# A change to a kernel

A Trainium2 kernel in Tile. Each change is traced through the code before it is run; then its result is given, and at the end why.

## The inputs

From the reference program:

~~~python
D_MODEL = 1024
BATCH = 1
SEQ = 2048
DEPTH = 1
HEAD_DIM = D_MODEL // 16
ATTN_HEADS = 6
ATTN_WIDTH = ATTN_HEADS * HEAD_DIM
ATTN_PATTERNS = ((128, 1), (512, 4), (2048, 16))
HEADS_PER_PATTERN = ATTN_HEADS // len(ATTN_PATTERNS)
CONV_GROUPS = 4
CONV_WIDTH = CONV_GROUPS * HEAD_DIM
CONV_TAPS = 31
LRU_HEADS = 6
LRU_WIDTH = LRU_HEADS * HEAD_DIM
LRU_CONV_TAPS = 4
LRU_C = 8.0
MIX_WIDTH = ATTN_WIDTH + CONV_WIDTH + LRU_WIDTH
D_FF = 4 * D_MODEL
RMS_EPS = 1e-6
LN_EPS = 1e-5
Q0 = 0
K0 = Q0 + ATTN_WIDTH
V0 = K0 + ATTN_WIDTH
CA0 = V0 + ATTN_WIDTH
CG0 = CA0 + CONV_WIDTH
LG0 = CG0 + CONV_WIDTH
LX0 = LG0 + LRU_WIDTH
IN_COLS = LX0 + LRU_WIDTH
kernel_name = "hymba_style_conv_dilattn_rglru_block"
_drawn_inputs = setup_inputs
def setup_inputs(seed: int = 0) -> dict:
    key = jax.random.key(seed)
    ks = jax.random.split(key, 20)
    n = jax.random.normal
    f32 = jnp.float32
    x = n(ks[0], (BATCH, SEQ, D_MODEL), f32)
    norm1_g = 1.0 + 0.02 * n(ks[1], (DEPTH, D_MODEL), f32)
    w_in = n(ks[2], (DEPTH, D_MODEL, IN_COLS), f32) * D_MODEL ** -0.5
    conv_dw_w = n(ks[3], (DEPTH, CONV_TAPS, CONV_WIDTH), f32) * CONV_TAPS ** -0.5
    conv_dw_b = 0.02 * n(ks[4], (DEPTH, CONV_WIDTH), f32)
    conv_ln_g = 1.0 + 0.02 * n(ks[5], (DEPTH, CONV_WIDTH), f32)
    conv_ln_b = 0.02 * n(ks[6], (DEPTH, CONV_WIDTH), f32)
    lru_conv_w = n(ks[7], (DEPTH, LRU_CONV_TAPS, LRU_WIDTH), f32) * LRU_CONV_TAPS ** -0.5
    lru_conv_b = 0.02 * n(ks[8], (DEPTH, LRU_WIDTH), f32)
    blk = LRU_WIDTH // LRU_HEADS
    lru_wa = n(ks[9], (DEPTH, LRU_HEADS, blk, blk), f32) * blk ** -0.5
    lru_ba = 0.02 * n(ks[10], (DEPTH, LRU_WIDTH), f32)
    lru_wx = n(ks[11], (DEPTH, LRU_HEADS, blk, blk), f32) * blk ** -0.5
    lru_bx = 0.02 * n(ks[12], (DEPTH, LRU_WIDTH), f32)
    a_c = jax.random.uniform(ks[13], (DEPTH, LRU_WIDTH), f32, 0.9, 0.999)
    a0 = a_c ** (1.0 / LRU_C)
    lru_lambda = jnp.log(a0) - jnp.log1p(-a0)
    w_out = n(ks[14], (DEPTH, MIX_WIDTH, D_MODEL), f32) * MIX_WIDTH ** -0.5
    norm2_g = 1.0 + 0.02 * n(ks[15], (DEPTH, D_MODEL), f32)
    w_up = n(ks[16], (DEPTH, D_MODEL, D_FF), f32) * D_MODEL ** -0.5
    w_down = n(ks[17], (DEPTH, D_FF, D_MODEL), f32) * D_FF ** -0.5
    final_g = 1.0 + 0.02 * n(ks[18], (D_MODEL,), f32)
    return {"x": x, "norm1_g": norm1_g, "w_in": w_in, "conv_dw_w": conv_dw_w, "conv_dw_b": conv_dw_b,
            "conv_ln_g": conv_ln_g, "conv_ln_b": conv_ln_b, "lru_conv_w": lru_conv_w, "lru_conv_b": lru_conv_b,
            "lru_wa": lru_wa, "lru_ba": lru_ba, "lru_wx": lru_wx, "lru_bx": lru_bx, "lru_lambda": lru_lambda,
            "w_out": w_out, "norm2_g": norm2_g, "w_up": w_up, "w_down": w_down, "final_g": final_g}
def setup_inputs(seed=0):
    import zlib
    import numpy as np
    out = dict(_drawn_inputs(seed))
    spreads = {}
    factors = {'norm1_g': 5.126,
     'conv_dw_b': 31.836,
     'conv_ln_g': 59.464,
     'conv_ln_b': 64.0,
     'lru_ba': 21.866,
     'lru_bx': 43.41,
     'norm2_g': 10.456,
     'final_g': 25.334,
     'lru_conv_b': 5.156}
    for name, (base, spread) in spreads.items():
        noise = np.random.default_rng([zlib.crc32(name.encode()), seed]).standard_normal(out[name].shape)
        drawn = base * np.exp(spread * noise) if base else spread * noise
        out[name] = __import__('jax').numpy.asarray(drawn.astype(out[name].dtype))
    for name, factor in factors.items():
        out[name] = (out[name] * factor).astype(out[name].dtype)
    return out
~~~

## The kernel

This version passes the check below. Parts that the changes do not touch are left out, as marked.

~~~python
import numpy as np
import concourse.bass as bass
import concourse.tile as tile
from concourse import mybir
F32 = mybir.dt.float32
F32R = mybir.dt.float32r
AF = mybir.ActivationFunctionType
OP = mybir.AluOpType
PSUM = bass.MemoryType.PSUM
P = 128
D = 1024
S = 2048
HS = 1024
NB = 512
KT = D // P
F = 4096
HD = 64
KH = KT // 2
TCKW = {"schedule_with_timeline_sim": False}
FT = F // P
NSET = FT // 2
MEAN = 256.0 / D
RMS_EPS = 1e-6
LN_EPS = 1e-5
TAPS = 31
LTAPS = 4
PATTERNS = ((128, 1), (512, 4), (2048, 16))
MASK = -1.0e30
LOW = -10_000_000
Q_T, K_T, V_T, CA_T, CG_T, LG_T, LX_T = 0, 3, 6, 9, 11, 13, 16
MIX_ORDER = [3, 4, 5, 6, 7, 0, 1, 2]
COLUMN_ORDER = ([11, 9, 12, 10, 0, 3, -1, 1, 4, 2, 5, 16, 13, 17, 14, 18, 15],
                [11, 9, 12, 10, 0, 3, 1, 4, 2, 5, 16, 13, 17, -1, 14, 18, 15])
VW = 3 * P
A11, A12, A22, S1, S2, S3, S4, A21 = range(8)
OUT_SHARE, UP_SHARE, DOWN_SHARE = 0.7, 1.0, 1.0
SCORES_AFTER = {4: (5, 0)}
T_AT = ((2, 3), (16, 17), (8, 9), (10, 11), (12, 13), (14, 15))
S_AT = ((0, 1), (4, 5), (6, 7), (18, 19), (20, 21), (22, 23))
PRODUCTS = (1, 2, 7, 6, 4, 5, 3)
MOVING = {1: A11, 2: A12, 7: S3, 6: S2, 4: A22, 5: S1, 3: S4}
VEC = {}
_n = 0
for _name, _w in (("norm1_g", KT), ("norm2_g", KT), ("final_g", KT), ("conv_dw_w", 2 * TAPS), ("conv_dw_b", 2),
                  ("conv_ln_g", 2), ("conv_ln_b", 2), ("lru_conv_w", 3 * LTAPS), ("lru_conv_b", 3),
                  ("lru_ba", 3), ("lru_bx", 3), ("lru_lambda", 3)):
    VEC[_name] = (_n, _w)
    _n += _w
VEC_N = _n
CONST_N = 6 * 256 + P
def shape_constants():
    c = np.zeros((P, CONST_N), np.float32)
    slopes = (2.0 ** (-8.0 * np.arange(1, 7) / 6)).astype(np.float32)
    i = np.arange(P)[:, None]
    j = np.arange(P)[None, :]
    for g, (window, dil) in enumerate(PATTERNS):
        if g < 2:
            prev, prev_ok = i + P - j, (i + P - j) <= window // dil
            own, own_ok = i - j, (i - j) >= 0
        else:
            same = (i // 64) == (j // 64)
            prev, prev_ok = 64 + (i % 64) - (j % 64), same
            own, own_ok = (i % 64) - (j % 64), same & ((i % 64) >= (j % 64))
        for h in range(2):
            s = slopes[2 * g + h]
            for n, (dist, ok) in enumerate(((prev, prev_ok), (own, own_ok))):
                bias = -s * (dil * dist).astype(np.float32)
                at = (2 * g + h) * 256 + n * P
                c[:, at:at + P] = np.where(ok, bias, np.float32(MASK))
    c[:, 6 * 256:] = np.eye(P, dtype=np.float32)
    return c
def body(tc, xt, w_in, w_v, w_out, w_up, w_down, vecs, lru_wa, lru_wx, consts, g_row, out, out_rows):
    nc = tc.nc
    pools = {}
    def pool(name, bufs, space=None, **kw):
        if space is not None:
            kw["space"] = space
        cm = tc.tile_pool(name=name, bufs=bufs, **kw)
        pools[name] = cm
        return cm.__enter__()
    def close(*names):
        for name in names:
            pools.pop(name).__exit__(None, None, None)
# ... lines 84 to 86 left out
    pool("edge", 1, side="right").tile([P, 8], F32, name="edge")
# ... lines 88 to 90 left out
    rounded = [(xa if i < 6 else xb).tile([P, 4 * HS], F32R, name=f"rounded{i}") for i in range(7)]
# ... lines 92 to 95 left out
    def X(i):
        return rounded[i // 4][:, i % 4 * HS:(i % 4 + 1) * HS]
    def ring(tiles):
        at = [0]
        def take():
            at[0] += 1
            return tiles[(at[0] - 1) % len(tiles)]
        return take
    slot = ring([X(i) for i in range(24)])
    wide_ring = ring([X(24 + i // 2)[:, i % 2 * NB:(i % 2 + 1) * NB] for i in range(8)])
    tmp_tile = ring([fp.tile([P, NB], F32, name=f"tmp{i}") for i in range(3)])
    raw_tile = ring([fp.tile([P, NB], F32, name=f"raw{i}") for i in range(5)])
    row_tile = ring([fp.tile([P, HS], F32, name=f"row{i}") for i in range(2)])
    def z_tile():
        return zp.tile([P, HS], F32, name="z", tag="Z")
    def wide_tile():
        return wp.tile([P, HS + 32], F32, name="wide", tag="W")
    def work(h):
        return wide_tile() if h == 0 else mtile()
    def mtile():
        return mp.tile([P, 544], F32, name="m", tag="M")
    def work_pair(h):
        if h == 0:
            t = wp.tile([P, HS + 32], F32R, name="wr", tag="W")
            return t[:, :NB], t[:, NB:HS]
        return tuple(mp.tile([P, 544], F32R, name="mr", tag="M")[:, :NB] for _ in range(2))
    taken = [0]
    def main_bank():
        taken[0] += 1
        return pm.tile([P, NB], F32, name="mm", tag="mm")
    def mix_bank():
        return px.tile([P, NB], F32, name="mb", tag="mb")
    def conv_bank():
        return pc.tile([P, NB], F32, name="cb", tag="cb")
    def low():
        return tc.high_priority(offset=LOW)
    def first():
        return tc.high_priority()
    zscr = tc.dram_tile([6, P, S], F32, name="zscr")
# ... lines 135 to 147 left out
    yscr = tc.dram_tile([KH, P, S], F32, name="yscr")
    gates_w = tc.dram_tile([3, P, 4 * P], F32, name="gates_w")
    cscr = tc.dram_tile([P, HS], F32, name="cscr")
    ident = cst.tile([P, P], F32, name="ident")
    ones_d = cst.tile([P, P], F32, name="ones_d")
    ones_cr = cst.tile([P, P], F32R, name="ones_cr")
    vec = cst.tile([P, VEC_N], F32, name="vec")
    nc.scalar.dma_start(vec, vecs)
    nc.gpsimd.memset(ones_d, 1.0 / D)
    nc.scalar.activation(ones_cr, ones_d, AF.Copy, scale=D / 256.0)
# ... lines 158 to 160 left out
    nc.vector.tensor_copy(warm[:, :NB].rearrange("p (j n) -> p j n", j=4), fill.unsqueeze(1).to_broadcast([P, 4, P]))
    warm_bank = conv_bank()
    for _ in range(9):
        nc.tensor.matmul(warm_bank, warm[:, :P], warm[:, :NB], start=True, stop=True)
    eps_r = cst.tile([P, 1], F32, name="eps_r")
    nc.gpsimd.memset(eps_r, RMS_EPS)
    eps_l = cst.tile([P, 1], F32, name="eps_l")
    nc.gpsimd.memset(eps_l, LN_EPS)
    rcol = [cst.tile([P, HS // P], F32, name=f"rcol{h}") for h in range(2)]
    root = cst.tile([P, 16], F32, name="root")
    first_sums = root[:, 8:12]
    splus = cst.tile([P, 16], F32, name="splus")
    stat = [cst.tile([P, 96], F32, name=f"stat{h}") for h in range(2)]
    ncol = [cst.tile([P, 48], F32, name=f"ncol{h}") for h in range(2)]
    def v(name, i=0, n=1):
        at = VEC[name][0] + i
        return vec[:, at:at + n]
    def setup():
        for m, w in enumerate((lru_wa, lru_wx)):
            raw = wide_tile()[:, :3 * P]
            nc.gpsimd.memset(raw, 0.0)
            for t in range(3):
                for j in range(2):
                    nc.sync.dma_start(raw[j * HD:(j + 1) * HD, t * P + j * HD:t * P + (j + 1) * HD], w[2 * t + j])
            gh, gl = X(22)[:, m * 3 * P:(m + 1) * 3 * P], X(23)[:, m * 3 * P:(m + 1) * 3 * P]
            split(raw, gh, gl)
            for part, a in ((m, gh), (2 + m, gl)):
                nc.sync.dma_start(gates_w.rearrange("t p n -> p t n")[:, :, part * P:(part + 1) * P],
                                  a.bitcast(F32).rearrange("p (t n) -> p t n", t=3))
        zero = cst.tile([P, 32], F32, name="zero")
# ... lines 191 to 213 left out
        for i in nc.cur_bb.bb.instructions[mark:]:
            if i.engine in late:
                tc.add_manual_dep(i, late[i.engine].name, mybir.DependencyInfo(
                    mybir.DependencyClass.NoSync, mybir.DependencyReason.DATA), reason="late")
    def split(raw, h, l, scale=None):
        if scale is None:
            nc.scalar.copy(h, raw)
            nc.vector.tensor_sub(l, raw, h.bitcast(F32))
        else:
            nc.scalar.activation(h, raw, AF.Copy, scale=scale)
            nc.vector.scalar_tensor_tensor(l, raw, scale, h.bitcast(F32), op0=OP.mult, op1=OP.subtract)
    def load_w(src, rest=None):
# ... lines 226 to 228 left out
        if rest is None:
            nc.sync.dma_start(raw, src)
            split(raw, h, l)
            return h, l
        def part(c, cast):
            nc.sync.dma_start(raw[:, c], src[:, c])
            cast(h[:, c], raw[:, c])
            nc.vector.tensor_sub(l[:, c], raw[:, c], h[:, c].bitcast(F32))
        part(slice(0, P), nc.vector.tensor_copy)
        rest.append(lambda: part(slice(P, n), nc.scalar.copy))
        return h, l
    def products(banks, w, n, a, first_, last_):
# ... lines 241 to 243 left out
        for b, bank in enumerate(banks):
            cols = slice(b * NB, (b + 1) * NB)
            nc.tensor.matmul(bank, wh[:, sl], ah[:, cols], start=first_, stop=False)
        for b, bank in enumerate(banks):
            cols = slice(b * NB, (b + 1) * NB)
            nc.tensor.matmul(bank, wh[:, sl], al[:, cols], start=False, stop=False)
        for b, bank in enumerate(banks):
            cols = slice(b * NB, (b + 1) * NB)
            nc.tensor.matmul(bank, wl[:, sl], ah[:, cols], start=False, stop=last_)
    def sum_squares(sq, k, blk, src):
        cols = slice(blk * NB, (blk + 1) * NB)
        if k == 0:
            nc.scalar.activation(sq[:, cols], src, AF.Square)
        else:
            t = tmp_tile()
            if last_square[0] is None or k < 3:
                last_square[0] = nc.scalar.activation(t, src, AF.Square)
            else:
                nc.scalar.activation(t, src, AF.Square)
            nc.vector.tensor_add(sq[:, cols], sq[:, cols], t)
    def total(bank, ones, pair):
        h, l = pair
        with first():
            nc.tensor.matmul(bank, ones, h, start=True, stop=False)
            nc.tensor.matmul(bank, ones, l, start=False, stop=True)
    def quarter_mean(bank, pair):
        nc.tensor.matmul(bank, ones_cr, pair[0], start=True, stop=False)
        nc.tensor.matmul(bank, ones_cr, pair[1], start=False, stop=True)
# ... lines 272 to 318 left out
    def inproj(h, after=None):
# ... lines 320 to 347 left out
        def norm():
            for blk in range(2):
                cols = slice(blk * NB, (blk + 1) * NB)
                pair = [X((8 if h else 16) + i)[:, cols] for i in range(2)]
                split(sq[:, cols], *pair)
                bank = main_bank() if h else (mix_bank, conv_bank)[blk]()
                with first():
                    quarter_mean(bank, pair)
                    nc.scalar.activation(r1[:, cols], bank, AF.Sqrt, bias=eps_r, scale=MEAN)
                    nc.vector.reciprocal(r1[:, cols], r1[:, cols])
        gates = {}
        tok = slice(h * HS, (h + 1) * HS)
        ptok = slice(32 + h * HS, 32 + (h + 1) * HS)
        def evac(t, banks):
            z = z_tile()
            for b, bank in enumerate(banks):
                cols = slice(b * NB, (b + 1) * NB)
                r = r1[:, cols]
                zc = z[:, cols]
                if t < CA_T:
# ... lines 368 to 373 left out
                    elif g == 2:
                        zc = z.rearrange("p (r s) -> p s r", r=16)[:, b * 32:(b + 1) * 32, :]
                        src = bank.rearrange("p (s r) -> p s r", r=16)
                        r = r.rearrange("p (s r) -> p s r", r=16)
                    with first():
                        if t < K_T:
                            nc.vector.scalar_tensor_tensor(zc, src, HD ** -0.5, r, op0=OP.mult, op1=OP.mult)
                        else:
                            nc.vector.tensor_mul(zc, src, r)
                else:
                    with first():
                        nc.vector.tensor_mul(zc, bank, r)
                    if CA_T <= t < CG_T:
# ... lines 387 to 391 left out
            elif t < LG_T:
                nc.scalar.activation(z, z, AF.Sigmoid)
                gates[t - CG_T] = z
            elif t < LX_T:
# ... lines 396 to 399 left out
        def project_v():
            if h == 0:
                with tc.issue_after(last_x[0].ins):
                    nc.sync.dma_start(ident, consts[:, 6 * 256:])
            nc.sync.dma_start(rscr[tok].rearrange("(a n) -> a n", a=1), r1[0:1, :])
            rows = raw_tile()[0:8, 0:P]
            nc.sync.dma_start(rows, rscr[tok].rearrange("(c p) -> c p", p=P))
            bank = (main_bank if h else conv_bank)()
            nc.tensor.transpose(bank[:, 0:HS // P], rows, ident[0:8, 0:8])
            nc.scalar.copy(rcol[h], bank[:, :HS // P])
            for c0 in range(0, HS // P, 4):
                banks = [main_bank()[:, :VW] for _ in range(4)]
                loaded = {}
                for k, part in [(k, half) for half in ((0, 1), (2, 3)) for k in range(2)] + [(k, range(4)) for k in range(2, KT)]:
                    if k not in loaded:
                        loaded[k] = load_w(w_v[k])
                    wh, wl = loaded[k]
                    ah, al = acts[k]
                    for i in part:
                        bank = banks[i]
                        c = slice((c0 + i) * P, (c0 + i + 1) * P)
                        nc.tensor.matmul(bank, ah[:, c], wh, start=k == 0, stop=False)
                        nc.tensor.matmul(bank, ah[:, c], wl, start=False, stop=False)
                        nc.tensor.matmul(bank, al[:, c], wh, start=False, stop=k == KT - 1)
                for i, bank in enumerate(banks):
                    c = c0 + i
                    if i % 2 == 0:
# ... lines 427 to 429 left out
                    nc.sync.dma_start(vscr[h * HS + c * P:h * HS + (c + 1) * P, :], o)
        for n, grp in enumerate(cols_):
            if grp[0] < 0:
                project_v()
                continue
            if after is not None:
                after(n)
# ... lines 437 to 439 left out
            else:
                project(src, grp, acts, KT, evac)
    def loads(h):
        return nc.gpsimd if h else nc.sync
    def stores(h):
        return nc.gpsimd if h else nc.sync
    def after_all(ins, earlier):
        for i in earlier:
            tc.add_manual_dep(ins, i.name, mybir.DependencyInfo(
                mybir.DependencyClass.NoSync, mybir.DependencyReason.DATA), reason="after")
    def conv_taps(t0, n, early, tiles=(0, 1)):
# ... lines 451 to 458 left out
        for k in range(TAPS):
            for t, u, a in zip(tiles, us, ys):
                w = v("conv_dw_w", t * TAPS + k)
                if k == 0:
# ... lines 463 to 468 left out
    def conv_norm(t0, yc, early):
# ... lines 470 to 477 left out
        yield 0
        bank = conv_bank()
        mark = len(nc.cur_bb.bb.instructions)
        total(bank, ones_cr, pair)
# ... lines 482 to 496 left out
        yield 0
        bank = conv_bank()
        mark = len(nc.cur_bb.bb.instructions)
        total(bank, ones_cr, pair)
        if early:
            after_all(nc.cur_bb.bb.instructions[mark], ready)
        yield 0
        nc.scalar.activation(s, bank, AF.Sqrt, bias=eps_l)
        nc.vector.reciprocal(s, s)
        yield 3.3
        for t, a in enumerate(yc):
            nc.vector.tensor_mul(a, a, s)
            nc.scalar.activation(a, a, AF.Silu, scale=v("conv_ln_g", t), bias=v("conv_ln_b", t))
        yield 1.4
        for t, a in enumerate(yc):
            q.dma_start(mscr[3 + t][:, t0:t0 + NB], a)
        yield 0
    def conv_whole(t0, n, early):
        ys = yield from conv_taps(t0, n, early)
        for c in range(0, n, NB):
            yield from conv_norm(t0 + c, [a[:, c:c + NB] for a in ys], early)
    def conv_ahead(t0):
        a, = yield from conv_taps(t0, HS, True, (0,))
        nc.sync.dma_start(cscr, a)
    def conv_rest(t0):
        for c in range(0, HS, NB):
            other = mtile()[:, :NB]
            nc.gpsimd.dma_start(other, cscr[:, c:c + NB])
            a, = yield from conv_taps(t0 + c, NB, False, (1,))
            yield from conv_norm(t0 + c, [other, a], False)
    state = cst.tile([P, 3], F32, name="state")
    rows_asked = []
    def mtile_r():
        return mp.tile([P, 544], F32R, name="mr", tag="M")[:, :NB]
    def lru_mixer(h):
        n = HS if h == 0 else NB
        early = {}
        if h == 0:
            early = dict(enumerate(work_pair(h)))
            for t in early:
                loads(h).dma_start(early[t].bitcast(F32), gates_w[t])
        for t0 in range(h * HS, (h + 1) * HS, n):
            for t in range(3):
                x = work(h)
                if t in early:
                    gw = early[t]
                else:
                    gw = mtile_r()
                asked = loads(h).dma_start(x[:, :n + 3], lscr[t][:, t0 + 29:t0 + n + 32])
                if h == 0:
                    rows_asked.append(asked.ins)
                if t not in early:
                    loads(h).dma_start(gw[:, :NB].bitcast(F32), gates_w[t])
                u = work(h)[:, :n]
                if h:
                    yield 0
                    yield 0
                nc.vector.tensor_scalar(u, x[:, 0:n], v("lru_conv_w", t * LTAPS), v("lru_conv_b", t), op0=OP.mult, op1=OP.add)
                for k in range(1, LTAPS):
                    if k == 2:
                        yield 1.3
                    nc.vector.scalar_tensor_tensor(u, x[:, k:k + n], v("lru_conv_w", t * LTAPS + k), u, op0=OP.mult, op1=OP.add)
                yield 1.5
                r, i = work(h)[:, :n], work(h)[:, :n]
                split_ = []
                for c in range(0, n, NB):
                    mark = len(nc.cur_bb.bb.instructions)
                    split_.append(work_pair(h))
                    split(u[:, c:c + NB], *split_[-1])
                    ready = nc.cur_bb.bb.instructions[mark:]
                    yield 0.7
                    yield 0
                for c, (uh, ul) in zip(range(0, n, NB), split_):
                    for m, (dst, name) in enumerate(((r, "lru_ba"), (i, "lru_bx"))):
                        bank = mix_bank() if h and m else conv_bank()
                        wh, wl = (gw[:, part * P:(part + 1) * P] for part in (m, 2 + m))
                        with first():
                            gate = nc.tensor.matmul(bank, wh, uh, start=True, stop=False)
                            if h == 0 and c == 0:
                                after_all(gate.ins, ready)
                            nc.tensor.matmul(bank, wh, ul, start=False, stop=False)
                            nc.tensor.matmul(bank, wl, uh, start=False, stop=True)
                        nc.scalar.activation(dst[:, c:c + NB], bank, AF.Sigmoid, bias=v(name, t))
                    yield 0
                nc.vector.tensor_mul(u, u, i)
                gg = work(h)[:, :n]
                loads(h).dma_start(gg, gscr[t][:, t0:t0 + n])
                a = work(h)[:, :n]
                nc.scalar.activation(a, r, AF.Exp, scale=splus[:, 12 + t:13 + t])
                nc.scalar.activation(r, r, AF.Tanh, scale=splus[:, 9 + t:10 + t])
                yield 0.7
                nc.scalar.activation(i, a, AF.Square)
                nc.vector.scalar_tensor_tensor(r, i, 1.0, r, op0=OP.add, op1=OP.mult)
                nc.scalar.activation(r, r, AF.Sqrt)
                yield 0.7
                nc.vector.tensor_mul(u, u, r)
                init = 0.0 if t0 == 0 else state[:, t:t + 1]
                nc.vector.tensor_tensor_scan(i, a, u, init, OP.mult, OP.add)
                if t0 + n < S:
# ... lines 596 to 600 left out
    def attn_loads(h):
        return nc.gpsimd
    def fetch_keys(h, g, bt, half):
# ... lines 604 to 610 left out
        for a in range(2):
            ap = slice(a * HD, (a + 1) * HD)
            load(raw[ap, :].rearrange("p (j n) -> p j n", j=2), zscr[Q_T + g][:, own].rearrange("(j p) n -> p j n", j=2))
        lows = []
        for j in range(2 if lead else 1):
            kl = mtile_r()[:, :width if lead else NB]
            lows.append(kl)
            rows = slice(j * HD, (j + 1) * HD)
            for a in range(2):
                dst = kl[a * HD:(a + 1) * HD, :].bitcast(F32)
                if g == 0 and lead:
                    load(dst, zscr[K_T + g][rows, c0 - lead:c0 + 256])
                elif lead:
                    at = c0 // back * back
                    src = zscr[K_T + g][rows, at - back:at + back].rearrange("p (b n) -> p b n", b=2)
                    load(dst.rearrange("p (b n) -> p b n", b=2), src[:, :, c0 - at:c0 - at + 256])
                else:
                    load(dst.rearrange("p (j n) -> p j n", j=2), zscr[K_T + g][:, own].rearrange("(j p) n -> p j n", j=2))
        vv = mtile()[:, :width]
        vc = slice(g * P, (g + 1) * P)
        if g == 0:
            load(vv.rearrange("p (b c) -> p b c", c=P), vscr[c0 - lead:c0 + 256, vc].rearrange("(b p) c -> p b c", p=P))
        else:
            for at, t in ((lead, 0),) + (((0, back),) if lead else ()):
                dst = vv[:, at:at + 256].rearrange("p (u c) -> p u c", u=2)
                if g == 1:
                    base = h * HS + bt * NB - t
                    src = vscr[base:base + NB, vc].rearrange("(s r) c -> s r c", r=4)
                    load(dst, src[:, 2 * half:2 * half + 2, :])
                else:
                    base = h * HS - t
                    src = vscr[base:base + HS, vc].rearrange("(s r e) c -> s r e c", r=8, e=2)
                    at_r = bt * 4 + half * 2
                    for e in range(2):
                        load(dst[e * HD:(e + 1) * HD], src[:, at_r:at_r + 2, e, :])
        return raw, lows, vv, lead
    def split_keys(raw, lows, vv, lead):
        qs = mtile_r()
        nc.scalar.copy(qs, raw)
        nc.vector.tensor_sub(qs[HD:, :], raw[HD:, :], qs[HD:, :].bitcast(F32))
        keys = []
        for kl in lows:
            kh = mtile_r()[:, :kl.shape[-1]]
            nc.scalar.copy(kh, kl.bitcast(F32))
            nc.vector.tensor_sub(kl, kl.bitcast(F32), kh.bitcast(F32))
            keys += [(kh, kl)] if lead else [(kh[:, j * 256:(j + 1) * 256], kl[:, j * 256:(j + 1) * 256]) for j in range(2)]
        return qs, keys, vv, lead
    def behind(ins, main):
        tc.add_manual_dep(ins, main.name, mybir.DependencyInfo(
            mybir.DependencyClass.Sync, mybir.DependencyReason.DATA), reason="pace")
    def mixers(h):
        if h:
            yield from attention(h)
            yield from combine(h)
            yield from conv_rest(HS)
            yield from lru_mixer(h)
        else:
            yield from attention(0)
            yield from conv_whole(0, HS, True)
            yield from lru_mixer(0)
            yield from combine(0)
    aside, chores, credit = [None], [], [0.0]
    def chore():
        if chores and next(chores[0], chores) is chores:
            chores.pop(0)
    mains, seen, settled = {}, [0], {}
    held_engines = (mybir.EngineType.PE, mybir.EngineType.DVE, mybir.EngineType.Activation)
    def attention(h):
        queued = []
        def chain(i):
            if queued:
                tc.add_manual_dep(i.ins, queued[-1].name, mybir.DependencyInfo(
                    mybir.DependencyClass.NoSync, mybir.DependencyReason.DATA), reason="chain")
            queued.append(i.ins)
        sets = [(g, bt, half) for g in range(3) for bt in range(2) for half in range(2)]
        t0 = h * HS
        def bias_of(g):
            b = mtile()[:, :NB]
            attn_loads(h).dma_start(b, consts[:, g * NB:(g + 1) * NB])
            return b
        bias = bias_of(0)
        if h == 0:
            behind(nc.cur_bb.bb.instructions[-1], last_square[0].ins)
# ... lines 694 to 720 left out
        def run_done():
            if done:
                for f in done.pop(0):
                    f()
        def values():
            nonlocal ob
            if turned[0][2] == 0:
                ob = mix_bank()
            for g, bt, u, prev, before, own, p, vv in reversed(turned):
                sl = slice(u * P, (u + 1) * P)
                for at in ((0, before), (P, own)):
                    if at[0] or prev:
                        for j in range(2):
                            hp = slice(j * HD, (j + 1) * HD)
                            c = slice(at[1] + j * HD, at[1] + (j + 1) * HD)
                            q = slice(j * 256 + at[0], j * 256 + at[0] + P)
                            with first():
                                chain(nc.tensor.matmul(ob[hp, sl], vv[:, c], p[:, q], start=not (at[0] and prev), stop=at[0] > 0))
            g, bt, u = turned.pop()[:3]
            turned.clear()
            if u == 3:
                batch_end(g, bt, ob)
        for n, (g, bt, half) in enumerate(sets):
            for uu in range(2):
                u = half * 2 + uu
# ... lines 746 to 753 left out
                neg = ncol[h][:, 2 * unit:2 * unit + 2]
                s = conv_bank() if h else mix_bank()
                sb = mtile()[:, :NB]
                lo = 0 if prev else P
                for j in range(2):
                    sc = s[:, j * 256:(j + 1) * 256]
                    with first():
                        for i, kk in enumerate(keys[j]):
                            if prev and g:
                                kk = kk.rearrange("p (b n) -> p b n", b=2)[:, :, uu * P:(uu + 1) * P]
# ... lines 764 to 790 left out
                def turn(g=g, bt=bt, u=u, prev=prev, before=before, own=own, sb=sb, vv=vv):
                    pt = mix_bank()
                    with first():
                        for i in range(4):
                            if i % 2 or prev:
                                chain(nc.tensor.transpose(pt[:, i * P:(i + 1) * P], sb[:, i * P:(i + 1) * P], ident))
                    if prev:
                        nc.scalar.copy(sb, pt)
                    else:
                        for j in range(2):
                            nc.scalar.copy(sb[:, j * 256 + P:j * 256 + 256], pt[:, j * 256 + P:j * 256 + 256])
                    turned.append((g, bt, u, prev, before, own, sb, vv))
# ... lines 803 to 814 left out
    def store_stats(h, g):
        st = stat[h][:, 32 * g:32 * (g + 1)]
        dst = sscr[g][h * HS:(h + 1) * HS]
        if g == 0:
            stores(h).dma_start(dst.rearrange("(u p) f -> p u f", p=P), st.rearrange("p (u f) -> p u f", f=4))
        elif g == 1:
            stores(h).dma_start(dst.rearrange("(b s r) f -> s b r f", b=2, r=4), st.rearrange("p (b r f) -> p b r f", b=2, r=4))
        else:
            for e in range(2):
                stores(h).dma_start(dst.rearrange("(s u e) f -> e s u f", u=8, e=2)[e],
                                    st[e * HD:(e + 1) * HD].rearrange("p (u f) -> p u f", f=4))
# ... lines 826 to 842 left out
        def wide(a):
            return a.unsqueeze(1).to_broadcast([P, 3, 16])
# ... lines 845 to 863 left out
        def scale():
            c, g, w, o = held.pop(0)
            nc.vector.tensor_mul(o, o, w)
            return c, g, o
# ... lines 868 to 887 left out
    def tick(share):
# ... lines 889 to 895 left out
        at = len(traced)
        cost = next(aside[0], None)
        for i in traced[at:]:
            if i.engine in held_engines and i.engine in mains:
                tc.add_manual_dep(i, mains[i.engine].name, mybir.DependencyInfo(
# ... lines 901 to 906 left out
    def hi(i):
        return X(i)[:, :NB]
    def lo(i):
        return X(i)[:, NB:]
    def f32(a):
        return a.bitcast(F32)
    def halves(raw, h, l):
        nc.scalar.copy(h, raw)
        nc.vector.tensor_sub(l, raw, f32(h))
    OPS = {A11: (0, 1, 8, 9), S2: (2, 24, 10, 11), S3: (3, 25, 12, 13), S1: (4, 5, 14, 15), A12: (6, 26, 16, 17),
           S4: (7, 27, 18, 19), A22: (20, 21, 22, 23)}
    ACTS = (16, 8)
    CHANNELS = (0, 4, 1, 5, 2, 6, 3, 7)
    def out_at(n):
        return 1 - n // 4 % 2, n % 4 + n // 8 * 4
    def act_load(h, m, n0, n1):
        i, t0 = ACTS[m] + n0, h * HS + m * NB
        k = MIX_ORDER[n0]
        dst = rounded[i // 4].rearrange("p (s b n) -> p s b n", s=4, b=2)[:, i % 4:i % 4 + n1 - n0, 1, :]
        nc.sync.dma_start(f32(dst), mscr[k:k + n1 - n0, :, t0:t0 + NB].rearrange("k p n -> p k n"))
    def act_split(m, n):
        i = ACTS[m] + n
        halves(f32(lo(i)), hi(i), lo(i))
    def out_pair(w, pairs):
        if w in (2, 3):
            return X(20 + 2 * w), X(21 + 2 * w)
        i = w % 4 * 2
        return pairs[i:i + 2]
    plain_w = {}
    def out_load(w, tile_):
        plain_w[w] = tile_
        nc.sync.dma_start(tile_, w_out[CHANNELS[w]])
    def out_split(w, pairs):
        wh, wl = out_pair(w, pairs)
        halves(plain_w.pop(w), wh, wl)
    def out_matmuls(n, pairs, banks, ks):
        m, w = out_at(n)
        wh, wl = out_pair(w, pairs)
        bank = banks[n % 4]
        b0 = ACTS[m]
        for k in ks:
            sl = slice(k * P, (k + 1) * P)
            nc.tensor.matmul(bank, wh[:, sl], hi(b0 + k), start=k == 0, stop=False)
            nc.tensor.matmul(bank, wh[:, sl], lo(b0 + k), start=False, stop=False)
            nc.tensor.matmul(bank, wl[:, sl], hi(b0 + k), start=False, stop=k == KT - 1)
    def out_first(pairs, tiles):
        out_load(0, tiles[0])
        out_load(1, tiles[1])
        for n0, n1 in ((0, 2), (2, 4), (4, 5), (5, 8)):
            act_load(0, 1, n0, n1)
        last_act = next(i for i in reversed(nc.cur_bb.bb.instructions) if i.engine == mybir.EngineType.Activation)
        with tc.issue_after(last_act):
            out_split(0, pairs)
            for n in range(KT):
                act_split(1, n)
            out_split(1, pairs)
    def out_second(h, tiles):
        out_load(2, tiles[0])
        out_load(3, tiles[1])
        for n0, n1 in ((0, 2), (2, 4), (4, 5), (5, 8)):
            act_load(h, 0, n0, n1)
    def low_tiles(h):
        lp = pool(f"low{h}", 1, side="right", reuse_waits="tile")
        wraw = lp.tile([P, 4 * NB], F32, name="wraw")
        more = [lp.tile([P, HS], F32R, name=f"pair{5 + i}") for i in range(3)]
        plain = lp.tile([P, 3 * NB], F32, name="low")
        twos = [lp.tile([P, HS], F32, name=f"two{i}") for i in range(5)]
        ones = [lp.tile([P, NB], F32, name=f"low{i}") for i in range(3)]
        both = [t[:, i * NB:(i + 1) * NB] for t in twos for i in range(2)]
        at = [wraw[:, i * NB:(i + 1) * NB] for i in range(4)] + [plain[:, i * NB:(i + 1) * NB] for i in range(3)]
        return wraw, plain, at + ones[:1] + both[:4] + ones[1:] + both[4:], more, twos
    class Weights:
        def __init__(self, wraw, plain, at, pairs):
            self.wraw, self.plain, self.at, self.pairs = wraw, plain, at, pairs
        def load(self, f):
            at = self.at
            nc.sync.dma_start(at[2], w_up[f][:, 2 * NB:3 * NB])
            nc.sync.dma_start(at[0], w_up[f][:, 0:NB])
            nc.sync.dma_start(at[4 + f % 2 * 2], w_up[f][:, NB:2 * NB])
        def sums(self, f):
            at, b22 = self.at, self.at[4 + f % 2 * 2]
            nc.vector.tensor_sub(at[3], at[2], at[0])
            nc.vector.tensor_sub(at[2], b22, at[2])
            nc.vector.tensor_sub(at[1], b22, at[3])
        def first(self):
            halves(self.wraw[:, :HS], self.pairs[0], self.pairs[1])
        def second(self):
            halves(self.wraw[:, HS:], self.pairs[2], self.pairs[3])
        def load_plain(self, f):
            nc.sync.dma_start(self.at[5], w_up[f][:, 3 * NB:])
        def before_fourth(self):
            nc.vector.tensor_sub(self.at[7], self.at[5], self.at[1])
        def plain_(self, f):
            halves(self.plain[:, f % 2 * NB:f % 2 * NB + HS], self.pairs[4], self.pairs[5])
        def fourth(self):
            halves(self.at[7], self.pairs[6][:, :NB], self.pairs[6][:, NB:])
        def of(self, i, f):
            if i == 4:
                return self.pairs[6][:, :NB], self.pairs[6][:, NB:]
            n, c = {1: (0, 0), 6: (0, 1), 7: (2, 0), 5: (2, 1)}.get(i, (4, (i + f + 1) % 2))
            return [self.pairs[n + j][:, c * NB:(c + 1) * NB] for j in range(2)]
    def sp_order():
        queued, mark = [], [len(nc.cur_bb.bb.instructions)]
        def in_order():
            for i in nc.cur_bb.bb.instructions[mark[0]:]:
                if i.engine == mybir.EngineType.SP:
                    if queued:
                        tc.add_manual_dep(i, queued[-1].name, mybir.DependencyInfo(
                            mybir.DependencyClass.NoSync, mybir.DependencyReason.DATA), reason="queue")
                    queued.append(i)
            mark[0] = len(nc.cur_bb.bb.instructions)
        return in_order
    def outproj(h, wts, banks, begun, twos):
        at, pairs = wts.at, wts.pairs
# ... lines 1021 to 1026 left out
        def where(n):
            m, w = out_at(n)
            return m, CHANNELS[w], slice(h * HS + m * NB, h * HS + (m + 1) * NB)
        def residual(n):
            m, d, tok = where(n)
            nc.sync.dma_start(e_at[n % es], xt[d][:, tok])
# ... lines 1033 to 1067 left out
        for n in range(16):
# ... lines 1069 to 1075 left out
            if 1 <= n < 4:
# ... lines 1077 to 1079 left out
                for i in nc.cur_bb.bb.instructions[mark:]:
                    if i.engine in settled:
                        tc.add_manual_dep(i, settled[i.engine].name, mybir.DependencyInfo(
# ... lines 1083 to 1106 left out
    def split_op(op, k, src):
        halves(src, hi(OPS[op][k]), lo(OPS[op][k]))
    def up(h, wts, banks, rest, prologue):
        sq, tiles = rest
        at = wts.at
        a_, b, d_ = banks[0], banks[1], banks[2:4]
        tile_ = ring(at[8:14])
        OF = {1: A11, 2: A12, 3: S4, 4: A22, 5: S1, 6: S2, 7: S3}
        def product(i, f, bank, fresh):
            wh, wl = wts.of(i, f)
            for k in range(KH):
                x = OPS[OF[i]][k]
                sl = slice(k * P, (k + 1) * P)
                kw = {} if fresh else {"skip_group_check": True}
                nc.tensor.matmul(bank, wh[:, sl], hi(x), start=fresh and k == 0, stop=False, **kw)
                nc.tensor.matmul(bank, wh[:, sl], lo(x), start=False, stop=False, **kw)
                nc.tensor.matmul(bank, wl[:, sl], hi(x), start=False, stop=k == KH - 1, **kw)
        def put(q, f, t):
            nc.sync.dma_start(fscr[h, q, f], t)
        def squared(t, src):
            with first():
                nc.scalar.activation(t, src, AF.Relu)
            nc.scalar.activation(t, t, AF.Square)
# ... lines 1130 to 1147 left out
            def extra(stage):
                if not f:
                    start_of(stage)
                elif last:
                    prologue(stage)
# ... lines 1153 to 1245 left out
    def down_steps(h, twos):
        kept, second = [], []
        plain_t = {t: twos[i] for t, i in ((2, 0), (3, 1), (0, 2), (4, 0), (5, 1), (1, 2))}
        def t_tiles(t):
            return [X(i) for i in T_AT[t % 6]]
        def s_tiles(g):
            return [X(i) for i in S_AT[g % 6]]
        def two(a):
            return a.rearrange("p (k n) -> p k n", k=2)
        def s_load(g):
            n, kp = divmod(g, 8)
            nc.sync.dma_start(two(f32(s_tiles(g)[1])),
                              fscr[h, MOVING[PRODUCTS[n]], 2 * kp:2 * kp + 2].rearrange("k p n -> p k n"))
        def s_split(g):
            sh, sl = s_tiles(g)
            halves(f32(sl), sh, sl)
        def t_load(t):
            n, kp = divmod(t, 8)
            i = PRODUCTS[n]
            def block(dst, a, b):
                rows = slice(16 * a + 2 * kp, 16 * a + 2 * kp + 2)
                nc.sync.dma_start(two(dst), w_down[rows, :, b * NB:(b + 1) * NB].rearrange("k p n -> p k n"))
            if i == 1:
                block(plain_t[t] if t in plain_t else second[t % 3], 0, 0)
            if i in (2, 7, 5):
                block(kept[kp], *{2: (1, 0), 7: (1, 1), 5: (0, 1)}[i])
            if i in (7, 6, 4, 5, 3):
                block(second[t % 3], *{7: (0, 1), 6: (0, 0), 4: (1, 0), 5: (0, 0), 3: (1, 1)}[i])
        def t_sum(t):
            n, kp = divmod(t, 8)
            i = PRODUCTS[n]
            if i in (7, 5):
                nc.vector.tensor_sub(kept[kp], kept[kp], second[t % 3])
            elif i == 6:
                nc.vector.tensor_add(kept[kp], kept[kp], second[t % 3])
            elif i == 4:
                nc.vector.tensor_sub(kept[kp], second[t % 3], kept[kp])
        def t_split(t):
            n, kp = divmod(t, 8)
            th, tl = t_tiles(t)
            halves(plain_t[t] if t in plain_t else second[t % 3] if n == 0 or PRODUCTS[n] == 3 else kept[kp], th, tl)
# ... lines 1287 to 1315 left out
    def down(h, steps, banks, hooks):
        s_load, s_split, s_tiles, t_load, t_sum, t_split, t_tiles, kept, second = steps
        lp = pool(f"early{h}", 1, reuse_waits="tile")
        kept.extend(lp.tile([P, HS], F32, name=f"kept{i}") for i in range(8))
        u = lp.tile([P, 4 * NB], F32, name="u")
        sp = pool(f"second{h}", 1, side="right", reuse_waits="tile")
        second.extend(sp.tile([P, HS], F32, name=f"second{i}") for i in range(3))
        rp = pool(f"late{h}", 1, side="right", reuse_waits="tile")
        mrow = rp.tile([P, HS], F32, name="mrow")
        z1, vv, z0 = (rp.tile([P, 4 * NB], F32, name=n) for n in ("z1", "v", "z0"))
        sq = {m: rp.tile([P, NB], F32, name=f"sum{m}") for m in (1, 0)}
        if h:
            g_rows, u_sq = (mtile()[:, :NB] for _ in range(2))
        tmps = [rp.tile([P, NB], F32, name=f"square{i}") for i in range(2)]
        def part(t, j):
            return t[:, j * NB:(j + 1) * NB]
        def tok(m):
            return slice(h * HS + m * NB, h * HS + (m + 1) * NB)
        def three(t):
            return t.rearrange("p (j n) -> p j n", j=4)
        def res_load(z, m, dh):
            nc.sync.dma_start(three(z), xscr[4 * dh:4 * dh + 4, :, tok(m)].rearrange("j p n -> p j n"))
        def res_scale(z, m):
            nc.vector.tensor_mul(three(z), three(z), mrow[:, m * NB:(m + 1) * NB].unsqueeze(1).to_broadcast([P, 4, NB]))
        def squares(m, z, fresh):
            for j in range(4):
                if fresh and j == 0:
                    nc.scalar.activation(sq[m], part(z, j), AF.Square)
                else:
                    t = tmps[j % 2]
                    nc.scalar.activation(t, part(z, j), AF.Square)
                    nc.vector.tensor_add(sq[m], sq[m], t)
                if j % 2:
                    yield
# ... lines 1350 to 1372 left out
        def scaled(m, zs):
            r = sq[m]
            for dh in (1, 0):
                for j in range(4):
                    d = 4 * dh + j
                    y = part(zs[dh], j)
                    nc.vector.scalar_tensor_tensor(y, y, v("final_g", d), r, op0=OP.mult, op1=OP.mult)
                    if j % 2:
                        yield
                        for q in (j - 1, j):
                            nc.gpsimd.dma_start(out[4 * dh + q][:, tok(m)], part(zs[dh], q))
        def turn(bank, z, c):
            for j in range(4):
                nc.tensor.transpose(bank[:, j * P:(j + 1) * P], z[:, j * NB + c * P:j * NB + (c + 1) * P], ident)
# ... lines 1387 to 1430 left out
        def ahead(g):
            mark = len(nc.cur_bb.bb.instructions)
            ahead_(g)
            if copied_out and g % 8 < 2:
                for i in nc.cur_bb.bb.instructions[mark:]:
                    if i.engine == mybir.EngineType.Activation and "DMA" not in type(i).__name__.upper():
                        after_all(i, copied_out[1:2])
            elif g % 8 == 2:
                copied_out.clear()
        def ahead_(g):
            for name, to, do in (("s load", 6, s_load), ("s split", 3, s_split), ("sum", 4, t_sum), ("split", 3, t_split), ("load", 6, t_load)):
                while upto[name] < min(g + to, 56):
                    do(upto[name])
                    upto[name] += 1
# ... lines 1445 to 1460 left out
        def evac(i, j):
            if i == 1:
                nc.scalar.copy(part(u, j), banks[j])
            elif i == 7:
                copied_out.append(nc.scalar.copy(part(vv, j), banks[j]).ins)
            elif i == 6:
                nc.vector.tensor_add(part(u, j), part(u, j), banks[j])
            else:
                z = {2: z0, 4: z1, 5: z0, 3: vv}[i]
                nc.vector.tensor_add(part(z, j), part(z, j), banks[j])
                if h and i == 5:
                    nc.vector.tensor_add(part(vv, j), part(vv, j), banks[j])
        def aside_of(n, kp):
            i = PRODUCTS[n]
# ... lines 1475 to 1501 left out
        for g in range(56):
# ... lines 1503 to 1509 left out
            for x in range(8):
# ... lines 1511 to 1520 left out
                elif kp == 7 and kk:
                    with first():
                        evac(i, j)
                if x in (3, 7) and (kp, x) not in ((7, 7), (0, 3)):
# ... lines 1525 to 1538 left out
        def again():
            nc.gpsimd.dma_start(three(z1), yscr[:, :, tok(0)].rearrange("j p n -> p j n"))
        return finish(0, (z1, vv), again)
    def run(gen):
        for _ in gen:
            pass
    inproj(0)
    with tc.issue_after(last_x[0].ins):
        setup()
    with tc.high_priority(offset=-1500):
        run(mixers(0))
    def left_pairs(h):
        bp = pool(f"pairs{h}", 1, reuse_waits="tile")
        return [bp.tile([P, HS], F32R, name=f"pair{i}") for i in range(5)]
    pairs = []
    def between(n):
        if n == 4:
            with tc.high_priority(offset=-1000):
                run(conv_ahead(HS))
        elif n == len(COLUMN_ORDER[1]) - 2:
            close("wide")
            pairs.extend(left_pairs(0))
            stage = pool("stage", 1, reuse_waits="tile")
            out_first(pairs, [stage.tile([P, HS], F32, name=f"stage{i}") for i in range(2)])
# ... lines 1563 to 1568 left out
    banks = [main.tile([P, NB], F32, name=f"bank{i}") for i in range(4)]
    banks = banks[taken[0] % 4:] + banks[:taken[0] % 4]
    begun = 0
    for h in range(2):
        wraw, plain, at, more, twos = low_tiles(h)
# ... lines 1574 to 1580 left out
        def hooks(kp):
# ... lines 1582 to 1584 left out
            elif h == 0 and kp == 1:
                close("early0")
                nb = pool("xb1", 1, reuse_waits="tile")
                rounded[6] = nb.tile([P, 4 * HS], F32R, name="rounded7")
# ... lines 1589 to 1614 left out
            for _ in range(3):
                next(tail)
            settled.update((i.engine, i) for i in nc.cur_bb.bb.instructions[mark:] if i.engine in held_engines)
            out_split(1, pairs)
            out_matmuls(1, pairs, banks, range(KH))
            next(tail)
            out_matmuls(1, pairs, banks, range(KH, KT))
            out_split(2, pairs)
            run(tail)
            close("late0", "second0")
            begun = 2
    for name in reversed(list(pools)):
        close(name)
_LAUNCH = (("xt", (KT, P, S)), ("w_in", (16, P, KT * P)), ("w_v", (KT, P, VW)), ("w_out", (KT, P, KT * P)), ("w_up", (NSET, P, 4 * NB)),
           ("w_down", (FT, P, D)), ("vecs", (P, VEC_N)), ("lru_wa", (6, HD, HD)), ("lru_wx", (6, HD, HD)),
           ("consts", (P, CONST_N)), ("g_row", (1, NB)))
def kernel(**inputs):
    import concourse.bacc as bacc
    from concourse.bass_utils import run_bass_kernel_spmd
    a = {k: np.asarray(x) for k, x in inputs.items()}
    def lhs(w, m):
        return w.reshape(KT, P, m, P).transpose(2, 1, 0, 3).reshape(m, P, KT * P)
    def chan(x):
        return x.reshape(-1, x.shape[-1] // P, P).transpose(2, 1, 0).reshape(P, -1)
    arrays = {
        "xt": a["x"][0].T.reshape(KT, P, S),
        "w_in": lhs(np.concatenate([a["w_in"][0][:, :V_T * P], a["w_in"][0][:, CA_T * P:]], axis=1), 16),
        "w_v": a["w_in"][0][:, V_T * P:CA_T * P].reshape(KT, P, VW),
        "w_out": lhs(a["w_out"][0].reshape(KT, P, D)[MIX_ORDER].reshape(D, D), KT),
        "w_up": lhs(a["w_up"][0], FT).reshape(2, NSET, P, 2, NB)[[0, 1, 1, 0], :, :, [0, 1, 0, 1]].transpose(1, 2, 0, 3).reshape(NSET, P, 4 * NB),
        "w_down": a["w_down"][0].reshape(FT, P, D),
        "vecs": np.concatenate([chan(a[n] if n == "final_g" else a[n][0]) for n in VEC], axis=1),
        "lru_wa": a["lru_wa"][0],
        "lru_wx": a["lru_wx"][0],
        "consts": shape_constants(),
        "g_row": a["final_g"].reshape(1, D)[:, NB:],
    }
    arrays = {f"in_{k}": np.ascontiguousarray(x) for k, x in arrays.items()}
    nc = bacc.Bacc("TRN2", target_bir_lowering=False, num_devices=1, dynamic_dma_scratch_size=4096)
    args = [nc.dram_tensor(f"in_{n}", shape, F32, kind="ExternalInput").ap() for n, shape in _LAUNCH]
    out = nc.dram_tensor("out", (KT, P, S), F32, kind="ExternalOutput").ap()
    out_rows = nc.dram_tensor("out_rows", (NB // P, P, D), F32, kind="ExternalOutput").ap()
    with tile.TileContext(nc, **TCKW) as tc:
        body(tc, *args, out, out_rows)
    r = run_bass_kernel_spmd(nc, [arrays], core_ids=[0])
    got = np.ascontiguousarray(r.results[0]["out"].reshape(D, S).T)
    got[HS:HS + NB] = r.results[0]["out_rows"].reshape(NB, D)
    return got.reshape(1, S, D)
~~~

## The check

Each version is built for the chip and then run in the instruction-level simulator with its race detector on. The run must end, and the outputs must be finite and agree with the reference within bounds. A version can fail by a data race, a semaphore race, a deadlock, NaN or inf, wrong values, a read of memory that it has not written, or a refusal by the build. The simulator fills memory that was never written with NaN and refuses most reads of bytes that still belong to an earlier tile. Tile gives a tile its slot at its first write; tiles of one tag take their slots in the order in which the code first writes them, while other ready work may be reordered; a deadlock over slots is found when the kernel is built.

## Change 1, to the kernel above

~~~diff
--- before.py
+++ after.py
@@ -46,7 +46,8 @@
                   ("lru_ba", 3), ("lru_bx", 3), ("lru_lambda", 3)):
     VEC[_name] = (_n, _w)
     _n += _w
-VEC_N = _n
+SWAPPED_AT = _n
+VEC_N = _n + 3
 CONST_N = 6 * 256 + P
 def shape_constants():
     c = np.zeros((P, CONST_N), np.float32)
@@ -546,7 +547,10 @@
                 if h == 0:
                     rows_asked.append(asked.ins)
                 if t not in early:
-                    loads(h).dma_start(gw[:, :NB].bitcast(F32), gates_w[t])
+                    for j in range(2):
+                        jp = slice(j * HD, (j + 1) * HD)
+                        loads(h).dma_start(gw[jp, :256].bitcast(F32).rearrange("p (q n) -> p q n", q=4),
+                                           gates_w[t][jp].rearrange("p (q n) -> p q n", q=4)[:, :, jp])
                 u = work(h)[:, :n]
                 if h:
                     yield 0
@@ -567,8 +571,22 @@
                     yield 0.7
                     yield 0
                 for c, (uh, ul) in zip(range(0, n, NB), split_):
+                    heads = slice(0, HD), slice(HD, P)
+                    if h:
+                        gate_banks = conv_bank(), mix_bank()
+                        with first():
+                            for part, (y, to) in enumerate(((uh, 0), (ul, 0), (uh, 1))):
+                                for bank, jp in zip(gate_banks, heads):
+                                    nc.tensor.matmul(bank, gw[jp, to * P:(to + 1) * P], y[jp], start=part == 0, stop=part == 2)
+                        for m, (dst, name) in enumerate(((r, "lru_ba"), (i, "lru_bx"))):
+                            for j, (bank, jp) in enumerate(zip(gate_banks, heads)):
+                                at = heads[m]
+                                b = v(name, t) if j == m else vec[:, SWAPPED_AT + t:SWAPPED_AT + t + 1]
+                                nc.scalar.activation(dst[jp, c:c + NB], bank[at], AF.Sigmoid, bias=b[at])
+                        yield 0
+                        continue
                     for m, (dst, name) in enumerate(((r, "lru_ba"), (i, "lru_bx"))):
-                        bank = mix_bank() if h and m else conv_bank()
+                        bank = conv_bank()
                         wh, wl = (gw[:, part * P:(part + 1) * P] for part in (m, 2 + m))
                         with first():
                             gate = nc.tensor.matmul(bank, wh, uh, start=True, stop=False)
@@ -1636,6 +1654,8 @@
         return w.reshape(KT, P, m, P).transpose(2, 1, 0, 3).reshape(m, P, KT * P)
     def chan(x):
         return x.reshape(-1, x.shape[-1] // P, P).transpose(2, 1, 0).reshape(P, -1)
+    upper, lower = (np.roll(chan(a[n][0]), HD, axis=0) for n in ("lru_ba", "lru_bx"))
+    swapped = np.concatenate([upper[:HD], lower[HD:]], axis=0)
     arrays = {
         "xt": a["x"][0].T.reshape(KT, P, S),
         "w_in": lhs(np.concatenate([a["w_in"][0][:, :V_T * P], a["w_in"][0][:, CA_T * P:]], axis=1), 16),
@@ -1643,7 +1663,7 @@
         "w_out": lhs(a["w_out"][0].reshape(KT, P, D)[MIX_ORDER].reshape(D, D), KT),
         "w_up": lhs(a["w_up"][0], FT).reshape(2, NSET, P, 2, NB)[[0, 1, 1, 0], :, :, [0, 1, 0, 1]].transpose(1, 2, 0, 3).reshape(NSET, P, 4 * NB),
         "w_down": a["w_down"][0].reshape(FT, P, D),
-        "vecs": np.concatenate([chan(a[n] if n == "final_g" else a[n][0]) for n in VEC], axis=1),
+        "vecs": np.concatenate([chan(a[n] if n == "final_g" else a[n][0]) for n in VEC] + [swapped], axis=1),
         "lru_wa": a["lru_wa"][0],
         "lru_wx": a["lru_wx"][0],
         "consts": shape_constants(),
~~~

### Trace

1. The diff by hunk.
 - Constants: `SWAPPED_AT = _n`, `VEC_N = _n + 3`. Widens `vec` and the `vecs` input by 12 bytes per partition.
 - Gate-weight load in `lru_mixer`, under `if t not in early`: two DMAs into `gw[jp, :256]` replace one into `gw[:, :NB]`. Tag M.
 - Gate compute: a new `if h:` branch with `gate_banks = conv_bank(), mix_bank()`, six matmuls with K=64, four activations on half the partitions, then `continue`. The old loop remains below and takes only `conv_bank()`.
 - Host: `swapped` is built from rolled `lru_ba` and `lru_bx`.
 - Host: `swapped` is appended to `vecs`.

2. Constants and host columns. `chan(a["lru_ba"][0])` takes 384 values to (1, 3, 128), then to [128, 3]. Rolling by 64 on axis 0 makes `upper[:64]` equal to rows 64..127 of `lru_ba`, and `lower[64:]` equal to rows 0..63 of `lru_bx`. `swapped` is [128, 3] and starts at column `_n`, because the loop over `VEC` fills exactly `_n` columns. `nc.scalar.dma_start(vec, vecs)` loads all `VEC_N` columns, so the bytes at `SWAPPED_AT + t` are written before use. The shape in `_LAUNCH` uses `VEC_N` too. This is consistent.

3. The new load. The source is `gates_w[t][jp]`, 64 x 512, viewed as 64 x 4 x 128 and cut to 64 x 4 x 64 by `[:, :, jp]`. The destination `gw[jp, :256]` is viewed as 64 x 4 x 64, so the shapes agree. `setup` stores `gh` as parts 0 and 1 and `gl` as parts 2 and 3. After both DMAs, on partitions 0..63, columns 0..63 hold the `lru_wa` high block of head 0, 64..127 the `lru_wx` high block, 128..191 the `lru_wa` low block and 192..255 the `lru_wx` low block. Partitions 64..127 hold the same for head 1. The partition comes from dim 0 and later dims stay in the row, as the Trainium skill's SBUF page asks. Columns 256..511 of `gw` are not written by this load.

4. The h = 1 matmuls. For j = 0 the stationary operand is `gw[0:64, 0:128]` (`to` 0) or `gw[0:64, 128:256]` (`to` 1), and the moving operand is `y[0:64]`. The sums are high x `uh`, high x `ul`, low x `uh`, the same three products as before; the dropped off-diagonal blocks are zeros from `nc.gpsimd.memset(raw, 0.0)`. Output partitions 0..63 get the `lru_wa` gate of head j and 64..127 the `lru_wx` gate. Only columns 0..255 are read, and all are written.
 Do two row tiles write one bank? The PSUM page names that as a collision for different row tiles. Here j = 0 (rows 0..63) writes `gate_banks[0]` and j = 1 (rows 64..127) writes `gate_banks[1]`, two separately allocated PSUM tiles, and two live tiles never share a bank. `start=part == 0` opens one group in each bank, so neither clears the other's bits. No collision.

5. The h = 1 activations. m = 0, j = 0: `bank[0:64]` of bank 0 goes to `r[0:64]` with `v("lru_ba", t)[0:64]`. m = 0, j = 1: `bank[0:64]` of bank 1 goes to `r[64:128]`, with swapped rows 0..63, which are `lru_ba` rows 64..127. m = 1, j = 0: `bank[64:128]` of bank 0 goes to `i[0:64]`, with swapped rows 64..127, which are `lru_bx` rows 0..63. m = 1, j = 1: bank 1, rows 64..127, own bias. All four cover `r` and `i` fully with right values. Starts are 0 or 64, and the bias starts where the input starts. The Trainium skill does not state a rule that an ACTIVATE's input and output must share a start partition.

6. Bank slots for h = 1. One conv bank and one mix bank per c and t were taken before as well; now both are held together. The first writes come in the order conv, mix, and the releases follow the four activations, which need these matmuls, `vec` and the tag M slots of `r` and `i`. No cycle shows in the printed lines. The pool sizes are left out.

7. Who else uses the changed load? The condition is `if t not in early`, not `if h`. For h = 0, `early = dict(enumerate(work_pair(h)))`; with h = 0, `work_pair` returns `t[:, :NB], t[:, NB:HS]`, two entries, keys 0 and 1. The loop is `for t in range(3)`.
 - h = 0, t = 0: `gw = early[0]`, loaded whole by `loads(h).dma_start(early[t].bitcast(F32), gates_w[t])`, 512 columns in the full layout.
 - h = 0, t = 1: the same with `early[1]`.
 - h = 0, t = 2: `gw = mtile_r()`, a fresh 512-column view of tag M, and `t not in early` holds. The new compact load runs, writing columns 0..255 only.
 - h = 1: `early` is `{}`, so all three t load compact, matching step 4.

8. What does h = 0, t = 2 read? `if h:` is false, so the old loop runs with n = 1024 and c = 0, 512. For m = 0, `part in (0, 2)` gives `wh = gw[:, 0:128]` and `wl = gw[:, 256:384]`. The third matmul, `nc.tensor.matmul(bank, wl, uh, start=False, stop=True)`, reads columns 256..383. For m = 1, `wl = gw[:, 384:512]`.
 Could another line fill columns 256..511 of this tile? `gw` is a new tile, and between `mtile_r()` and the matmuls its only write is the load of step 3; `x`, `u`, `r`, `i` and the `work_pair` operands are other tiles. For h = 0 those come from tag W through `wide_tile()` or `work_pair`, and cannot serve as a write to this tile. So these columns are unwritten by this tile.
 The M slot was used earlier: `mixers(0)` runs `attention(0)` before `lru_mixer(0)`, and it takes M tiles such as `sb = mtile()[:, :NB]`. The bytes either hold an earlier tile's data or were never written. The simulator refuses the first, and the second is NaN. Both are a read of memory this tile never wrote.

9. The same trip also reads wrong but written data. `wh` for m = 0 is `gw[:, 0:128]`, which now holds the `lru_wa` and `lru_wx` blocks side by side in place of the block-diagonal `lru_wa`. `wh` for m = 1, `gw[:, 128:256]`, is two low blocks. Values would be wrong even without the stale read, but the simulator meets the read at the third matmul of the first m, before any output is compared.

10. Is an earlier stop likely? The build needs legal operands: the matmuls have K = 64 from partitions 0 and 64 for both operands, M = 128, N = 512, output in one bank. The TensorE page allows row groups at 0/32/64/96. The DMA has 64-element runs and 3-D patterns on both sides. No refusal follows from the printed lines. A race is not indicated: Tile orders the two DMAs into `gw` before the matmuls that read it.

11. Weighing. The h = 1 branch is sound in layout, bias and banks. The fault is the shared load at h = 0, t = 2: the compact form fills 256 columns, while the unchanged h = 0 loop uses the 512-column layout. It occurs on every schedule, since `run(mixers(0))` always reaches t = 2. Ranked first is the read of columns 256..383 that this tile never wrote; second, and later, are the wrong gates from the misread columns 0..255. Forecast: the simulator stops on a read of unwritten or earlier-tile bytes in the third gate matmul for t = 2 of the first half.

Verdict before the run: it reads memory that it has not written, or goes out of bounds (chance of passing: 3 in 100).

### Result

The version read memory that it had not written, or went out of bounds.

~~~text
RuntimeError: Attempt to read data for sbuf tensor mr_2499 (id: 202) accessed memory that's potentially conflicting with
  - mr_2138 (line 531, 
~~~

## Trying a fix

Steps 7 and 8 found this: `mr_2499` fits `gw` at h = 0, t = 2, read beyond column 255. Line 531, the return in `mtile_r`, belongs to the earlier tile `mr_2138`; the message is cut after it. The first half needs its full load again.

~~~diff
--- before.py
+++ after.py
@@ -547,5 +547,7 @@
                 if h == 0:
                     rows_asked.append(asked.ins)
-                if t not in early:
+                if h == 0 and t not in early:
+                    loads(h).dma_start(gw[:, :NB].bitcast(F32), gates_w[t])
+                elif h:
                     for j in range(2):
                         jp = slice(j * HD, (j + 1) * HD)
~~~

At h = 0, t = 2 the tile again gets all 512 columns in the layout that the old loop reads; h = 1 keeps the compact load and reads only its 256 columns. No tile, slot or byte is added. What the first stop hid is the second half: row tiles of 64 partitions, two banks held together, and activations that cross from partition 0 to 64. Steps 4 to 6 found these sound, so a pass is likely. Chance of passing: 85 in 100.

The patched version passed the check.

The pass confirms that the first half again has the layout its loop reads, and that the second half's half-height matmuls, held banks and crossing activations run together; the patched version was not run on a chip. The patch cures the fault and adds no ordering. It gives up the compact load for one tile, h = 0 and t = 2. The code shows another place: that trip's reader could take the compact layout instead.

## Why change 1 failed

The rule that decides is that, for most reads, a tile's bytes may be read only after that tile has written them, and bytes that still belong to an earlier tile are refused. It comes from the check's text, and the message shows the refusal. The message does not name the reading instruction; the third gate matmul at t = 2 is likely.

Before the change one full load of 512 columns served every t outside `early`, in both halves, so the guard `if t not in early` needed no test of `h`.

A chip would be harmed too, by the code: stale bytes enter as the low part, and columns 0..255 hold blocks in the wrong layout (not run).

The trace in hindsight. The forecast was right. Steps 7 and 8 decided it: the two keys of `early`, then `wl` from columns 256..511. Step 8 left open whether the slot held old data or nothing; the message settles it as an earlier tile's. Step 6 rested on pool sizes that are left out; the pass of the patched version shows that holding a conv and a mix bank together builds and runs in the simulator. The second fault of step 9, the misread columns 0..255, is gone in the patched version, because the first half again loads the full layout.

To carry over. When a load changes to a compact layout for one branch, check that its guard matches the guard of the reader: run every trip of the loop for both halves, including the trip that a prefetch dictionary does not cover.
